# A change to a kernel

A Trainium2 kernel in raw Bass. Each change is traced through the code before it is run; then its result is given, and at the end why.

## The inputs

From the reference program:

~~~python
D_MODEL = 1024
BATCH = 1
SEQ = 256
DEPTH = 2
N_MIXERS = 2
HEAD_DIM = 64
N_HEADS = D_MODEL // HEAD_DIM
N_KV = 4
GQA = N_HEADS // N_KV
ROT_DIM = HEAD_DIM // 4
ROPE_THETA = 500000.0
NORM_EPS = 1e-6
Q_W = N_HEADS * HEAD_DIM
KV_W = N_KV * HEAD_DIM
CMP_LEN = 32
CMP_STRIDE = 16
CMP_HID = 4 * HEAD_DIM
SEL_BLOCK = 64
SEL_COUNT = 8
WINDOW = 256
NSA_Q_BLOCK = 32
NSA_IN = 2 * Q_W + 6 * KV_W + 3 * N_HEADS
MOBA_BLOCK = 256
MOBA_TOPK = 3
MOBA_Q_BLOCK = 8
MOBA_IN = 2 * Q_W + 2 * KV_W
N_A = (DEPTH + 1) // 2
N_B = DEPTH // 2
DEPTH_2 = 1
N_HEADS_A = 8
N_KV_A = 2
GROUP_A = N_HEADS_A // N_KV_A
N_HEADS_B = 8
WINDOW_2 = 128
WIN_BLOCK = 128
T5_BUCKETS = 32
T5_MAX_DIST = 128
GRID_W = 64
NA_ROWS = 8
NA_COLS = 16
PEER_HEADS = 8
PEER_KEYS = 128
N_EXPERTS = PEER_KEYS * PEER_KEYS
PEER_QDIM = 256
PEER_HALF = PEER_QDIM // 2
PEER_TOPK = 16
PEER_CHUNK = 128
EPS = 1e-6
NEG = -1e30
W_QA = N_HEADS_A * HEAD_DIM
W_KVA = N_KV_A * HEAD_DIM
W_B = N_HEADS_B * HEAD_DIM
def setup_inputs(seed=0):
    out = dict(first_inputs(seed))
    for name, value in second_inputs(seed + 1).items():
        if name != "x":
            out[name + "_2"] = value
    return out
def setup_inputs(seed=0):
    import zlib
    import numpy as np
    out = dict(_drawn_inputs(seed))
    spreads = {}
    factors = {'norm_g': 6.432,
     'ada_b': 2.982,
     'nsa_q_norm': 8.0,
     'nsa_k_norm': 8.0,
     'nsa_cmp_pe': 3.628,
     'nsa_cmp_b1': 8.0,
     'nsa_gate_b': 5.795,
     'moba_q_norm': 8.0,
     'moba_k_norm': 8.0,
     'norm1_g_2': 21.429,
     'sink_a_2': 8.0,
     'out_norm_a_2': 44.288,
     'out_norm_b_2': 36.448,
     'final_g_2': 8.618,
     'b_ada_2': 4.033,
     't5_table_2': 8.0,
     'rpb_b_2': 8.0,
     'norm2_g_2': 8.0,
     'w_query_2': 4.751,
     'sub_keys_2': 4.713,
     'u_experts_2': 5.243,
     'v_experts_2': 4.731}
    for name, (base, spread) in spreads.items():
        noise = np.random.default_rng([zlib.crc32(name.encode()), seed]).standard_normal(out[name].shape)
        drawn = base * np.exp(spread * noise) if base else spread * noise
        out[name] = __import__('jax').numpy.asarray(drawn.astype(out[name].dtype))
    for name, factor in factors.items():
        out[name] = (out[name] * factor).astype(out[name].dtype)
    return out
~~~

## The kernel

This version passes the check below. Parts that the changes do not touch are left out, as marked.

~~~python
from contextlib import ExitStack
import numpy as np
import concourse.bass as bass
from concourse import mybir
F32 = mybir.dt.float32
F32R = mybir.dt.float32r
I32 = mybir.dt.int32
U32 = mybir.dt.uint32
ALU = mybir.AluOpType
ACT = mybir.ActivationFunctionType
AX = mybir.AxisListType.X
P = 128
S = 256
NT = S // P
D = 1024
DC = D // P
HD = 64
NH = 16
NKV = 4
GQA = NH // NKV
ROT = HD // 4
HALF = ROT // 2
THETA = 500000.0
EPS = 1e-6
CMP_LEN, CMP_STRIDE = 32, 16
NCMP = (S - CMP_LEN) // CMP_STRIDE + 1
CPAD = 32
CMP_HID = 4 * HD
NPAIR = CMP_LEN * HD // P
NEG = -1e30
FLOOR = -1e29
WT = 512
RING = 3
ARENA = 32768
TOK = 4
FIRST_Z = 48
LEAD = 2
TAIL_Z = 4
HA, HB = 8, 8
KVA = 2
PH, PK, PTOP = 8, 128, 16
BLK = 4
COLS = [("c", 8), ("c_2", 8), ("norm_g", 16), ("ada_b", 48), ("b_ada_2", 48), ("norm1_g_2", 8), ("norm2_g_2", 8),
        ("out_norm_a_2", 4), ("out_norm_b_2", 4), ("nsa_cmp_b1", 4)]
ROWS = [("nsa_q_norm", HD), ("nsa_k_norm", 3 * HD), ("moba_q_norm", HD), ("moba_k_norm", HD), ("nsa_gate_b", 3 * NH),
        ("sink_a_2", HA)]
def offsets(table):
    at, out = 0, {}
    for name, n in table:
        out[name] = (at, at + n)
        at += n
    return out, at
COL_AT, NCOL = offsets(COLS)
ROW_AT, NROW = offsets(ROWS)
class Line:
    def __init__(self, nc, stack, eng, name):
        self.eng, self.sem, self.count, self.seen = eng, stack.enter_context(nc.semaphore(name)), 0, {}
        self.name = name
    def need(self, *marks):
        for m in marks:
            if m is not None and self.seen.get(m[0].name, 0) < m[1]:
                self.eng.wait_ge(m[0], m[1])
                self.seen[m[0].name] = m[1]
    def did(self, inst):
        self.count += 1
        inst.then_inc(self.sem, 1)
        return (self.sem, self.count)
    def last(self):
        return (self.sem, self.count) if self.count else None
class Load:
    def __init__(self, nc, stack, name):
        self.sem, self.n = stack.enter_context(nc.semaphore(name)), 0
    def did(self, inst):
        self.n += 16
        inst.then_inc(self.sem, 16)
        return (self.sem, self.n)
class Bank:
    def __init__(self, tensor):
        self.t, self.free = tensor, None
def program(nc, a, dbg):
    with ExitStack() as st:
        build(nc, st, a, dbg)
def build(nc, st, a, dbg):
    V, A, G, T, Y = (Line(nc, st, e, n) for e, n in (
        (nc.vector, "vec"), (nc.scalar, "act"), (nc.gpsimd, "pool"), (nc.tensor, "pe"), (nc.sync, "sp")))
    ve, ac, po, pe, sy = nc.vector, nc.scalar, nc.gpsimd, nc.tensor, nc.sync
    def sb(name, shape, dt=F32):
        return st.enter_context(nc.sbuf_tensor(name, shape, dt))
    arena = sb("arena", [P, ARENA])
    top = [0]
    def carve(shape, stack, dt=F32):
        n = int(np.prod(shape[1:]))
        at = top[0]
        top[0] = at + n
        assert top[0] <= ARENA, (top[0], ARENA)
        stack.callback(top.__setitem__, 0, at)
        view = arena[0:shape[0], at:at + n]
        if dt != F32:
            view = view.bitcast(dt)
        names = "abcd"[:len(shape) - 1]
        if len(shape) == 2:
            return view
        return view.rearrange(f"p ({' '.join(names)}) -> p {' '.join(names)}", **dict(zip(names, shape[1:])))
    stores = []
    def load(dst, src, name, eng=None):
        return Load(nc, st, name).did((eng or sy).dma_start(dst, src))
    def meet(with_loads=False):
        marks = [e.last() for e in (V, A, G, T)]
        for e in (V, A, G, T) if not with_loads else (V, A, G, T, Y):
            e.need(*[m for m in marks if m is not None])
    banks = [Bank(st.enter_context(nc.psum_tensor(f"bank{i}", [P, 512], F32))) for i in range(8)]
    turn = {"proj": 0, "spare": 0}
    spare_pair = [2]
    def proj_bank():
        b = banks[turn["proj"] % 2]
        turn["proj"] += 1
        return b
    def spare_bank():
        b = banks[spare_pair[0] + turn["spare"] % 2]
        turn["spare"] += 1
        return b
    later = []
    def run_later():
        due = later[:]
        later.clear()
        for work in due:
            work()
# ... lines 128 to 146 left out
    st.callback(layers.close)
    raw_all = sb("raw", [P, 4, D])
    ring = [raw_all[:].rearrange("p a n -> p (a n)")] + [carve([P, DC * WT], layers) for i in range(RING - 1)]
    hT = carve([P, DC, S], layers)
    def col(name, lo=0, hi=None):
        s, e = COL_AT[name]
        return cols[:, s + lo:(e if hi is None else s + hi)]
    def row(name, lo=0, hi=None):
        s, e = ROW_AT[name]
        return rows[:, s + lo:(e if hi is None else s + hi)]
# ... lines 157 to 163 left out
    def stream(src, chunks, width):
        i = streamed[0] % RING
        streamed[0] += 1
        Y.need(slot_free[i])
        tile = ring[i][:, 0:chunks * width].rearrange("p (c n) -> p c n", c=chunks)
        return tile, slot_load[i].did(sy.dma_start(tile, src.rearrange("(c p) n -> p c n", p=P))), i
    m_z = G.did(po.memset(ident[:], 0.0))
    G.need(m_z)
    m_ident = G.did(po.affine_select(out=ident[:], in_=ident[:], compare_op=ALU.not_equal, fill=1.0, base=0,
                                     pattern=[[-1, P]], channel_multiplier=1))
    m_z = G.did(po.memset(causal[:], 0.0))
    m_p = G.did(po.memset(pow_half[:], -0.5))
    m_ones = G.did(po.memset(ones[:], 1.0))
    m_c0 = G.did(po.memset(cmp_mask[:], 0.0))
    G.need(m_z)
    m_causal = G.did(po.affine_select(out=causal[:, P:S], in_=causal[:, P:S], compare_op=ALU.is_ge, fill=NEG, base=0,
                                      pattern=[[-1, P]], channel_multiplier=1))
    G.need(m_c0)
    for t in range(NT):
        m = G.did(po.affine_select(out=cmp_mask[:, t, :], in_=cmp_mask[:, t, :], compare_op=ALU.is_ge, fill=NEG,
                                   base=t * P - (CMP_LEN - 1), pattern=[[-CMP_STRIDE, CPAD]], channel_multiplier=1))
    G.need(m)
    m_cmask = G.did(po.memset(cmp_mask[:, :, NCMP:CPAD], NEG))
    m_iota = G.did(po.iota(iota_k[:], [[1, P]], base=0, channel_multiplier=0, allow_small_or_imprecise_dtypes=True))
    m_pow = m_p
    freq = carve([P, HALF], layers)
    ang = carve([P, 4, NT + 1, HALF], layers)
    posf = carve([P, NT + 1], layers)
    for j in range(HALF):
        m_f = G.did(po.memset(freq[:, j:j + 1], float(np.float32(THETA) ** np.float32(-2.0 * j / ROT))))
    V.need(m_pos)
    m = V.did(ve.tensor_copy(posf[:], pos_i[:]))
# ... lines 196 to 216 left out
    pi32 = 3.1415925
    m = V.did(ve.tensor_scalar(ang[:, 0], ang[:, 0], pi32, -pi32, ALU.min, ALU.max))
    V.need(m)
    m = V.did(ve.scalar_tensor_tensor(out=ang[:, 2], in0=ang[:, 0], scalar=-1.0, in1=ang[:, 0], op0=ALU.mult,
# ... lines 221 to 238 left out
    CHUNKS = 4
# ... lines 240 to 245 left out
    def ask_chunks():
        while chunk_count["asked"] < min(len(chunk_order), chunk_count["used"] + CHUNKS):
            i, (l, j, c) = chunk_count["asked"] % CHUNKS, chunk_order[chunk_count["asked"]]
            src = a["ada_w"][l] if l < 2 else a["w_ada_2"]
            A.need(chunk_free[i])
            chunk_mark[i] = chunk_load[i].did(ac.dma_start(chunk_buf[i], src[c * P:(c + 1) * P, j * WT:(j + 1) * WT]))
            chunk_count["asked"] += 1
    def ada_steps(layer, j):
# ... lines 254 to 294 left out
        def sum_partitions():
# ... lines 296 to 305 left out
            else:
# ... lines 307 to 310 left out
                A.need(acc_read[k], gate_read[gate_of(layer, j)])
                b.free = A.did(ac.activation(gate_row[gate_of(layer, j)][:, half * 512:(half + 1) * 512], b.t[:], ACT.Copy))
            ada_mark[layer, j] = b.free
        later.append(sum_partitions)
    def gate_of(layer, j):
        return 1 if layer == 1 or j >= 6 else 0
# ... lines 317 to 321 left out
    FIRST = fillers[0:4]
    chunk_order = [(*f, c) for f in fillers[4:] if not isinstance(f, str) for c in range(DC)]
    ada_mark = {}
    current = []
    def trickle(n):
        while n > 0:
            if not current:
                if not fillers or isinstance(fillers[0], str):
                    return
                current.append(ada_steps(*fillers.pop(0)))
                next(current[0])
            if next(current[0], "end") == "end":
                current.clear()
            n -= 1
    def ensure(layer, js):
        while any((layer, j) not in ada_mark for j in js):
            trickle(DC)
            run_later()
        return [ada_mark[layer, j] for j in js]
    def row_rstd(dst, src, width, marks, scratch):
        V.need(*marks)
        m = V.did(ve.tensor_tensor_reduce(out=scratch, in0=src, in1=src, scale=1.0, scalar=0.0, op0=ALU.mult,
                                          op1=ALU.add, accum_out=dst))
        V.need(m)
        m = V.did(ve.tensor_scalar(dst, dst, 1.0 / width, EPS, ALU.mult, ALU.add))
        G.need(m, m_pow)
        return G.did(po.tensor_tensor(dst, dst, pow_half[:, 0:1], ALU.pow))
    def to_columns(src, marks, put):
        out = []
        for half in range(2):
            b = spare_bank()
            T.need(b.free, m_ident, *marks)
            for i in range(4):
                c = 4 * half + i
                last = pe.transpose(b.t[:, i * P:(i + 1) * P], src[:, c * P:(c + 1) * P], ident[:])
            b.free = put(half, b.t, T.did(last))
            out.append(b.free)
        return out
# ... lines 360 to 380 left out
        def normalised(t):
            V.need(row_rstd(stat[:, t:t + 1], x[:, t, :], D, [x_mark[t]], xn[t]))
            m_xn[t] = V.did(ve.tensor_scalar(xn[t], x[:, t, :], stat[:, t:t + 1], None, ALU.mult))
        def turn_over(t):
            h_mark[t] = to_columns(xn[t], [m_xn[t]], scaled_columns(t, mod_a, ada[layer][:, shift:shift + DC]))
        def begin():
            V.need(A.last(), G.last())
            normalised(0)
            V.need(*ensure(layer, range(shift // 4, shift // 4 + 4)))
            m_mod = V.did(ve.scalar_tensor_tensor(out=mod_a[:], in0=ada[layer][:, scale:scale + DC], scalar=1.0,
                                                  in1=norm, op0=ALU.add, op1=ALU.mult))
            V.need(m_mod)
            A.need(m_mod)
        def finish():
            h_mark[:] = [None] * NT
            turn_over(0)
            normalised(1)
            later.append(lambda: turn_over(1))
        return begin, finish
    def project(src, width, use, tile=None):
        w, m_w, slot = tile or stream(src, DC, width)
        for t in range(NT):
            b = proj_bank()
            T.need(b.free, m_w, *h_mark[t])
            for c in range(DC):
                last = pe.matmul(b.t[:, 0:width], hT[:, c, t * P:(t + 1) * P], w[:, c, :], start=c == 0,
                                 stop=c == DC - 1)
            slot_free[slot] = m = T.did(last)
            run_later()
            b.free = use(t, b.t[:, 0:width], m)
            trickle(4 if width == WT else 2)
# ... lines 412 to 414 left out
        w, m_w, slot = tile or stream(src, DC, width)
# ... lines 416 to 425 left out
    def head_norm(src, dst, n, g, tab, post, tmp, marks, g_heads=None):
# ... lines 427 to 434 left out
        G.need(m, m_pow)
        m = G.did(po.tensor_tensor(hn[0:np_, 0:n], hn[0:np_, 0:n], pow_half[0:np_, 0:n], ALU.pow))
        V.need(m)
        m_src = V.did(ve.tensor_tensor(d3, s3, hn[0:np_, 0:n].unsqueeze(2).broadcast_to([np_, n, HD]), ALU.mult))
# ... lines 439 to 454 left out
            def turn_over():
                b = spare_bank()
                T.need(b.free, mq, m_ident)
                for i in range(4):
                    last = pe.transpose(b.t[:, i * P:(i + 1) * P], qn[:, i * P:(i + 1) * P], ident[:])
                A.need(T.did(last))
                b.free = A.did(ac.activation(qT[:, 4 * j:4 * j + 4, t * P:(t + 1) * P],
                                             b.t[:].rearrange("p (i n) -> p i n", i=4), ACT.Copy))
# ... lines 463 to 476 left out
            def turn_over():
                b = spare_bank()
                T.need(b.free, mk, m_ident)
                for i in range(NKV):
                    last = pe.transpose(b.t[:, i * P:(i + 1) * P], dup[:, i * P:(i + 1) * P], ident[:])
                A.need(T.did(last))
                b.free = A.did(ac.activation(kT[:, :, t * P:(t + 1) * P], b.t[:].rearrange("p (i n) -> p i n", i=NKV),
                                             ACT.Copy))
# ... lines 485 to 493 left out
    def add_outputs(head, n, v_dims, probs):
        c, half = head // 2, slice(HD * (head % 2), HD * (head % 2) + HD)
        key = (6 + c // 4, head % 2)
        out = banks[key[0]].t[half, (c % 4) * P:(c % 4 + n) * P].rearrange("p (h q) -> p h q", q=P)
        inst = pe.matmul(out, v_dims, probs, start=key not in opened, stop=True, skip_group_check=True)
        opened.add(key)
        return inst
# ... lines 501 to 515 left out
        def of_heads(x, hs):
            return x[:, hs[0]:hs[-1] + 1:2]
# ... lines 518 to 561 left out
        def turned(u):
            t, w, hs, _ = units[u]
            b = banks[4 + u % 2]
            T.need(b.free, m_nm[u])
            for i in range(len(hs) * w // P):
                last = pe.transpose(b.t[:, i * P:(i + 1) * P], soft["probs"][u % 3][:, i * P:(i + 1) * P], ident[:])
            m_tr[u] = T.did(last)
            soft_read["probs"][u % 3] = m_tr[u]
            A.need(m_tr[u], soft_read["probsT"][u % 2])
            b.free = m_cp[u] = A.did(ac.activation(soft["probsT"][u % 2][:], b.t[:], ACT.Copy))
# ... lines 572 to 603 left out
    def times_z(zT):
        def done(t, m):
            V.need(m)
            out = []
            for half in range(2):
                cs, ts = slice(4 * half, 4 * half + 4), slice(t * P, (t + 1) * P)
                out.append(V.did(ve.tensor_tensor(hT[:, cs, ts], banks[6 + half].t[:].rearrange("p (c q) -> p c q", c=4),
                                                  zT[:, cs, ts], ALU.mult)))
            oz_mark[t] = out
            return out
        return done
# ... lines 615 to 645 left out
    def z_cols(zT, j):
        def use(i, ps, m):
            A.need(m)
            return A.did(ac.activation(zT[:, 4 * j + i, :], ps, ACT.Silu))
        return use
    def causal_bias(h, t, w):
        return causal[:, P:S] if w == P else causal[:]
    with ExitStack() as s0:
# ... lines 654 to 678 left out
        m_w2 = load(w2[:], a["nsa_cmp_w2"].rearrange("i (c p) d -> p i c d", p=P), "ld_w2", ac)
        mz1 = G.did(po.memset(hid[:], 0.0))
        mz2 = G.did(po.memset(vbd[:], 0.0))
        def x2_use(i2):
            def use(blk, ps, m):
                V.need(m)
                for g2 in range(2):
                    src = ps[g2 * HD:(g2 + 1) * HD, :].rearrange("p (m u) -> p u m", u=2)
                    for par in range(2):
                        mm = V.did(ve.tensor_copy(x2[par * HD:(par + 1) * HD, 2 * blk + g2, :], src[:, par, :]))
                return mm
            return use
        xpe_mark, xpe_read, hid_mark = [None], [None], [None]
        def cmp_inputs(i):
            lo = NH * HD + i * NKV * HD
            project_cols(w_in[:, lo:lo + NKV * HD], NKV * HD, x2_use(i))
            V.need(V.last(), m_pe, xpe_read[0])
            for g in range(NKV):
                flat = x2[:, g, :]
                for c0 in (0, 8):
                    src = x2[:, g, c0:c0 + 8 * NCMP].rearrange("p (n c) -> p c n", c=8)
                    m = V.did(ve.tensor_tensor(xpe[:, c0:c0 + 8, g, :], src,
                                               pe_sb[:, i, c0:c0 + 8].unsqueeze(2).broadcast_to([P, 8, NCMP]), ALU.add))
            xpe_mark[0] = m
        def cmp_hidden(i):
# ... lines 704 to 712 left out
            for hb in range(2):
                m = A.did(ac.activation(hid[:, hb, :, 0:NCMP],
                                        b.t[:, hb * 64:hb * 64 + NKV * NCMP].rearrange("p (g n) -> p g n", g=NKV),
                                        ACT.Gelu_apprx_tanh, bias=col("nsa_cmp_b1", 2 * i + hb, 2 * i + hb + 1)))
            b.free = hid_mark[0] = m
        cmp_mark = {}
        def cmp_outputs(i):
# ... lines 720 to 725 left out
            if i == 0:
                _, mk = head_norm(b.t[:, 0:HD], kc_n[:, 0:HD], 1, row("nsa_k_norm", 0, HD), NT, 1.0, kc_t[:], [m])
                b.free = mk
                G.need(mk)
                mk = G.did(po.tensor_copy(kc_n[:, HD:2 * HD], kc_n[:, 0:HD]))
                def turn_over():
                    b2 = spare_bank()
                    T.need(b2.free, mk, m_ident)
                    V.need(T.did(pe.transpose(b2.t[:, 0:P], kc_n[:], ident[:])))
                    b2.free = cmp_mark["k"] = V.did(ve.tensor_copy(kcT[:], b2.t[:, 0:P]))
# ... lines 736 to 741 left out
        def keys_values(i):
            lo = NH * HD + (2 + 2 * i) * NKV * HD
            project(w_in[:, lo:lo + WT], WT,
                    kv_tile_use(kTs[i], vs[i], row("nsa_k_norm", (i + 1) * HD, (i + 2) * HD), bufs))
        def queries(j):
            project(w_in[:, j * WT:(j + 1) * WT], WT, q_tile_use(qT, j, row("nsa_q_norm"), qbufs))
        lo = NH * HD + 6 * NKV * HD
        def gate_use(t, ps, m):
            V.need(m, m_rows, A.last())
            m_s = V.did(ve.tensor_tensor(gtmp[:], ps, row("nsa_gate_b"), ALU.add))
            A.need(m_s)
            A.did(ac.activation(gates[:, :, t, :], gtmp[:].rearrange("p (h b) -> p b h", b=3), ACT.Sigmoid))
            return m_s
# ... lines 755 to 772 left out
        def cmp_scores(t):
# ... lines 774 to 789 left out
            V.need(m)
            m = V.did(ve.tensor_reduce(red[:, 0, :], sm3, AX, ALU.max))
            V.need(m)
            m = V.did(ve.tensor_scalar(red[:, 0, :], red[:, 0, :], FLOOR, None, ALU.max))
            V.need(m)
            m = V.did(ve.tensor_tensor(sm3, sm3, red[:, 0, :].unsqueeze(2).broadcast_to([P, NH, CPAD]), ALU.subtract))
            A.need(m)
            m = A.did(ac.activation(sm3, sm3, ACT.Exp))
            V.need(m)
            V.need(V.did(ve.tensor_reduce(red[:, 1, :], sm3, AX, ALU.add)))
            V.need(V.did(ve.tensor_scalar(red[:, 1, :], red[:, 1, :], 1e-30, None, ALU.max)))
            m = V.did(ve.reciprocal(red[:, 2, :], red[:, 1, :]))
            V.need(m)
# ... lines 803 to 808 left out
        def cmp_turned(t):
            T.need(cmp_probs[0], banks[4].free)
            for r in range(GQA):
                last = pe.transpose(banks[4].t[:, r * P:(r + 1) * P],
                                    smc[:, r % 2, NKV * (r // 2):NKV * (r // 2 + 1)].rearrange("p g n -> p (g n)"), ident[:])
            V.need(T.did(last))
            banks[4].free = cmp_copied[t] = V.did(ve.tensor_copy(cmp_pT[:, t], banks[4].t[:].rearrange("p (r q) -> p r q", r=GQA)))
        def cmp_values(t):
            T.need(cmp_copied[t], cmp_mark["v"])
            for par in range(2):
                for g in range(NKV):
                    add_outputs(GQA * g + par, 2, vbd[:, g, :], cmp_pT[:, t, par:GQA:2, :])
        stages = [(cmp_scores, 0), (cmp_turned, 0), (cmp_scores, 1), (cmp_turned, 1)]
        def run_stage(n):
            f, t = stages[n]
            f(t)
            if n + 1 < len(stages):
                later.append(lambda: run_stage(n + 1))
# ... lines 827 to 832 left out
        def branch(i):
            return (lambda h, w: kTs[i][half_of(h), h // GQA, 0:w],
                    lambda h, k: vs[i][:, k, (h // GQA) * HD:(h // GQA + 1) * HD], lambda h: h // GQA, gates[:, i + 1])
# ... lines 836 to 871 left out
    with ExitStack() as s2:
# ... lines 873 to 883 left out
        def q_use(first):
            def use(i, ps, m):
                A.need(m)
                return A.did(ac.activation(qT[:, first + i, :], ps, ACT.Copy, scale=HD ** -0.5))
            return use
        project_cols(w_in[:, 0:wa], wa, q_use(0))
        m_ba = load(bias_a[:], a["bias_a"], "ld_ba", ac)
        def ka_use(i, ps, m):
            V.need(m)
            for g in range(KVA):
                for dup in range(2):
                    mm = V.did(ve.tensor_copy(kaT[dup * HD:(dup + 1) * HD, g, :], ps[g * HD:(g + 1) * HD, :]))
            return mm
        kv_w, *kv_rest = stream(w_in[:, wa:wa + 2 * wk], DC, 2 * wk)
        project_cols(None, wk, ka_use, (kv_w[:, :, 0:wk], *kv_rest))
        def v_use(dst):
            def use(t, ps, m):
                V.need(m)
                return V.did(ve.tensor_copy(dst[:, t, :], ps))
            return use
# ... lines 904 to 907 left out
        def kb_use(i, ps, m):
            V.need(m)
            return V.did(ve.tensor_copy(kbT[:, i, :], ps))
# ... lines 911 to 916 left out
        def bias_of(h, t, w):
            return bias_a[:, h, P * (1 - t):P * (3 - t)] if h < HA else bias_b[:, t, h - HA, :]
# ... lines 919 to 921 left out
        def normed(t, m):
# ... lines 923 to 933 left out
            def sum_squares():
                b = spare_bank()
                T.need(b.free, m_s, m_ones)
                for half in range(2):
                    for c in range(4):
                        last = pe.matmul(b.t[:, half:half + 1], squares[:, 4 * half + c, :], ones[:, 0:1], start=c == 0,
                                         stop=c == 3)
                squares_read[0] = T.did(last)
                V.need(squares_read[0])
                b.free = V.did(ve.tensor_scalar(rstds[:, t, :], b.t[:, 0:2], 1.0 / (HA * HD), EPS, ALU.mult, ALU.add))
                G.need(b.free, m_pow)
                V.need(G.did(po.tensor_tensor(rstds[:, t, :], rstds[:, t, :], pow_half[:, 0:2], ALU.pow)))
            later.append(sum_squares)
            return oz_mark[t]
# ... lines 948 to 956 left out
        gated_out(a["w_out_2"], 2, s2, begin, lambda t, half: rstds[:, t, half:half + 1])
        assert not fillers
        if "x3" in dbg:
            Y.need(*x_mark)
            stores.append(load(dbg["x3"].rearrange("(t p) d -> p t d", p=P), x[:], "st_x3"))
        finish()
        run_later()
        meet()
    split = {}
    for name in ("u", "v"):
        split[name] = [[sb(f"{name}_{part}{k}", [P, D], F32R) for k in range(2)] for part in ("hi", "lo")]
    h_hi, h_lo = sb("h_hi", [P, DC, S], F32R), sb("h_lo", [P, DC, S], F32R)
    a_hi, a_lo = ([sb(f"a_{part}{k}", [P, S], F32R) for k in range(2)] for part in ("hi", "lo"))
    zpast = [gate_row[0][:, k * S:(k + 1) * S] for k in range(2)]
    def new_sem(name):
        return st.enter_context(nc.semaphore(name))
    s_uhi, s_ulo, s_vhi, s_vlo, s_z, s_gelu, s_a, s_out, s_link = (
        new_sem(n) for n in ("s_uhi", "s_ulo", "s_vhi", "s_vlo", "s_z", "s_gelu", "s_a", "s_out", "s_link"))
    for e, s in ((ac, s_uhi), (po, s_ulo), (ac, s_vhi), (ve, s_vlo), (pe, s_z), (ac, s_gelu), (ve, s_a), (pe, s_out), (ve, s_link)):
        e.sem_inc(s, 2)
    mat = arena[:, 0:PK * S].rearrange("p (e t) -> p e t", e=PK)
    zbank, outb = banks[0:2], banks[4:8]
    quad = [(split[n][0][k][:], split[n][1][k][:]) for n in ("u", "v") for k in range(2)]
    s_quad = [new_sem(f"s_load_quad{k}") for k in range(4)]
    def z_product(b, slot, k):
        pe.wait_ge(s_ulo, b + 3)
        pe.wait_ge(s_gelu, b + 1)
        u_hi, u_lo = (quad[slot][x].rearrange("p (c e) -> p c e", c=DC) for x in range(2))
        n = 0
        for c in range(DC):
            for u, h in ((u_hi, h_hi), (u_hi, h_lo), (u_lo, h_hi)):
                last = pe.matmul(zbank[k].t[:, 0:S], u[:, c, :], h[:, c, :], start=n == 0, stop=n == 3 * DC - 1)
                n += 1
        last.then_inc(s_z, 1)
    def out_matmuls(b, k, slot):
        pe.wait_ge(s_vlo, b + 3)
        pe.wait_ge(s_a, b + 3)
        for t in range(NT):
            for n, (x, y) in enumerate(((a_hi, 0), (a_hi, 1), (a_lo, 0))):
                for h in range(2):
                    last = pe.matmul(outb[2 * t + h].t[:], x[k][:, t * P:(t + 1) * P],
                                     quad[slot][y][:, h * 512:(h + 1) * 512], start=b == 0 and n == 0,
                                     stop=b == PK - 1 and n == 2, skip_group_check=True)
        last.then_inc(s_out, 1)
    def split_a(b, k, src):
        ve.wait_ge(s_out, b + 1)
        ve.tensor_copy(a_hi[k][:], src).then_inc(s_link, 1)
        ve.wait_ge(s_link, b + 3)
        ve.tensor_tensor(a_lo[k][:], src, a_hi[k][:].bitcast(F32), ALU.subtract).then_inc(s_a, 1)
    def quad_load(b, slot):
        if not isinstance(b, int):
            sy.wait_ge(s_ulo, b - 1)
        sy.dma_start(raw_all[:, slot, :], a["u"][bass.ds(b, 1)].rearrange("o p n -> (o p) n")).then_inc(s_quad[slot], 16)
    def quad_split(b, turn, slot):
        ac.wait_ge(s_quad[slot], turn * 16 + 16)
        if not isinstance(b, int):
            ac.wait_ge(s_z, b - 1)
        ac.activation(quad[slot][0], raw_all[:, slot, :], ACT.Copy).then_inc(s_uhi, 1)
        po.wait_ge(s_uhi, b + 3)
        po.tensor_tensor(quad[slot][1], raw_all[:, slot, :], quad[slot][0].bitcast(F32), ALU.subtract).then_inc(s_ulo, 1)
    with ExitStack() as s3:
        V.need(*[m for ms in h_mark for m in ms])
        m_hh = V.did(ve.tensor_copy(h_hi[:], hT[:]))
        V.need(m_hh)
        m_hl = V.did(ve.tensor_tensor(h_lo[:], hT[:], h_hi[:].bitcast(F32), ALU.subtract))
        top[0] = max(top[0], FIRST_Z * S)
        qsT = carve([P, 2 * PH, S], s3)
        keysT = carve([P, 2 * PH, PK], s3)
        sc = carve([P, NT, 2 * PH, PK], s3)
        sc2 = carve([P, 2, PK], s3)
        top_v, top_f = (carve([P, NT, PH, 2, PTOP], s3) for _ in range(2))
        top_i = carve([P, NT, PH, 2, PTOP], s3, U32)
        cand, eq = (qsT[:, 8 * x:8 * x + 8, :].rearrange("p (h) (i j) -> p h i j", j=PTOP) for x in range(2))
        cand2 = carve([P, 2, PTOP * PTOP], s3)
        best = carve([P, PH, PTOP], s3)
        best_i = carve([P, PH, PTOP], s3, U32)
        rank_u = carve([P, 2, PH, PTOP], s3, U32)
        rank = carve([P, 2, PH, PTOP], s3)
        hk = carve([P, NT, 3, PH, PTOP], s3)
        weight = carve([P, NT, PH, PTOP], s3)
        gsum = carve([P, PH], s3)
        m_keys = load(keysT, a["keysT"], "ld_keys", ac)
        def top16(src, work, vals, idx, marks):
            V.need(V.last(), *marks)
            m = V.did(ve.max(vals[:, 0:8], src))
            V.need(m)
            V.did(ve.max_index(idx[:, 0:8], vals[:, 0:8], src))
            m = V.did(ve.match_replace(work, vals[:, 0:8], src, -3.4e38))
            V.need(m)
            m = V.did(ve.max(vals[:, 8:16], work))
            V.need(m)
            return V.did(ve.max_index(idx[:, 8:16], vals[:, 8:16], work))
        m_scored = []
        def scores(j, m_q):
            for t in range(NT):
                b = banks[2 + t]
                T.need(b.free, m_q, m_keys)
                for i in range(4):
                    hh = 4 * j + i
                    last = pe.matmul(b.t[:, i * PK:(i + 1) * PK], qsT[:, hh, t * P:(t + 1) * P], keysT[:, hh, :],
                                     start=True, stop=True)
                m = T.did(last)
                m_scored[:] = [m]
                A.need(m)
                b.free = m_sc = A.did(ac.activation(sc[:, t, 4 * j:4 * j + 4, :], b.t[:].rearrange("p (i n) -> p i n", i=4),
                                                    ACT.Copy))
                for hh in range(4 * j, 4 * j + 4):
                    top16(sc[:, t, hh, :], sc2[:, hh % 2, :], top_v[:, t, hh // 2, hh % 2, :], top_i[:, t, hh // 2, hh % 2, :],
                          [m_sc])
        for j in range(4):
            def use(i, ps, m, j=j):
                A.need(m)
                return A.did(ac.activation(qsT[:, 4 * j + i, :], ps, ACT.Copy))
            project_cols(a["w_query_2"][:, j * WT:(j + 1) * WT], WT, use)
            later.append(lambda j=j, m_q=A.last(): scores(j, m_q))
        Y.need(slot_free[0])
        for k in range(4):
            quad_load(k, k)
        run_later()
        for k in range(4):
            quad_split(k, 0, k)
        for e in (T, Y, A, G):
            e.need(m_hl, T.last(), A.last())
        def kept_block(i, k, ahead):
            b = i * 4 + k
            z_product(b, k, k % 2)
            ac.wait_ge(s_z, b + 3)
            ac.activation(mat[:, bass.ds(b, 1), :].rearrange("p o t -> p (o t)"), zbank[k % 2].t[:, 0:S],
                          ACT.Gelu_apprx_tanh).then_inc(s_gelu, 1)
            if ahead:
                if isinstance(b, int):
                    sy.wait_ge(s_ulo, b + 3)
                    ac.wait_ge(s_z, b + 3)
                quad_load(b + 4, k)
                quad_split(b + 4, i + 1, k)
        with nc.Fori(0, FIRST_Z // 4 - 1, engines=(mybir.EngineType.SP, mybir.EngineType.Activation, mybir.EngineType.Pool,
                                                   mybir.EngineType.PE)) as i:
            for k in range(4):
                kept_block(i, k, True)
        for k in range(4):
            kept_block(FIRST_Z // 4 - 1, k, k < 3)
        for t in range(NT):
            V.need(V.last())
# ... lines 1100 to 1113 left out
                                           iota_k[:, 0:PTOP].unsqueeze(1).unsqueeze(1).broadcast_to([P, PH, PTOP, PTOP]),
                                           ALU.is_equal))
                V.need(m)
                m = V.did(ve.tensor_tensor(eq, eq, top_f[:, t, :, side, :].unsqueeze(2).broadcast_to([P, PH, PTOP, PTOP]),
                                           ALU.mult))
                V.need(m)
                m = V.did(ve.tensor_reduce(hk[:, t, side], eq, AX, ALU.add))
            V.need(m)
            m = V.did(ve.tensor_tensor(weight[:, t], best, best[:, :, 0:1].broadcast_to([P, PH, PTOP]), ALU.subtract))
        A.need(m)
        m = A.did(ac.activation(weight, weight, ACT.Exp))
        for t in range(NT):
            V.need(m, V.last())
            mm = V.did(ve.tensor_reduce(gsum, weight[:, t], AX, ALU.add))
            V.need(mm)
            mm = V.did(ve.reciprocal(gsum, gsum))
            V.need(mm)
            mm = V.did(ve.tensor_tensor(hk[:, t, 2], weight[:, t], gsum.unsqueeze(2).broadcast_to([P, PH, PTOP]), ALU.mult))
            b = banks[2 + t]
            T.need(mm, b.free)
            for i in range(3):
                last = pe.transpose(b.t[:, i * P:(i + 1) * P], hk[:, t, i].rearrange("p h k -> p (h k)"), ident[:])
            mm = T.did(last)
            V.need(mm)
            b.free = V.did(ve.tensor_copy(hkT[:, :, t * P:(t + 1) * P], b.t[:, 0:3 * P].rearrange("p (i n) -> p i n", i=3)))
        if "hk" in dbg:
            Y.need(V.last())
            stores.append(load(dbg["hk"], hkT[:], "st_hk"))
            V.need(stores[-1])
        m_hkT = V.last()
    layers.close()
    n_group = S // TOK
    s_one, s_weighted, s_gm, s_gc, s_gx, s_past = (
        new_sem(n) for n in ("s_one", "s_weighted", "s_gate_mm", "s_gate_copy", "s_gate_mul", "s_past"))
    one_hot = split["v"][0][1][:].rearrange("p (k j n) -> p k j n", k=2, j=TOK)
    weighted = raw_all[:, 3, :].rearrange("p (k j n) -> p k j n", k=2, j=TOK)
    iota_w = iota_k[:].unsqueeze(1).broadcast_to([P, TOK, P])
    z_before = [FIRST_Z + LEAD + (g + 1) * (PK - FIRST_Z - LEAD - TAIL_Z) // n_group for g in range(n_group)]
    def u_slot(b):
        return (b - FIRST_Z) % 3
    def u_next(b):
        if b >= PK:
            return
        slot = u_slot(b)
        sy.wait_ge(s_ulo, b)
        quad_load(b, slot)
        turn = FIRST_Z // 4 + (b - FIRST_Z) // 3
        ac.wait_ge(s_z, b)
        quad_split(b, turn, slot)
    def gate_bank(g):
        return banks[2 + g % 6]
    def one_hots(g):
        k = g % 2
        if g == 0:
            ve.wait_ge(s_ulo, FIRST_Z + 2)
            ve.wait_ge(s_z, FIRST_Z + 2)
        if g >= 2:
            ve.wait_ge(s_gm, g - 1)
        ve.tensor_tensor(one_hot[:, k], iota_w, hkT[:, 0, g * TOK:(g + 1) * TOK].unsqueeze(2).broadcast_to([P, TOK, P]),
                         ALU.is_equal).then_inc(s_one, 1)
        for j in range(TOK):
            t = g * TOK + j
            last = ve.tensor_scalar(weighted[:, k, j, :], iota_k[:], hkT[:, 1, t:t + 1], hkT[:, 2, t:t + 1], ALU.is_equal,
                                    ALU.mult)
        last.then_inc(s_weighted, 1)
    def gate_matmuls(g):
        pe.wait_ge(s_one, g + 1)
        pe.wait_ge(s_weighted, g + 1)
        if g >= 6:
            pe.wait_ge(s_gc, g - 5)
            pe.wait_ge(s_gx, g - 5)
        for j in range(TOK):
            last = pe.matmul(gate_bank(g).t[:, j * P:(j + 1) * P], one_hot[:, g % 2, j, :].bitcast(F32),
                             weighted[:, g % 2, j, :], start=True, stop=True)
        last.then_inc(s_gm, 1)
    def gates_of(g, lo, hi):
        return gate_bank(g).t[:].rearrange("p (k e) -> p e k", k=TOK)[:, lo:hi, :], mat[:, lo:hi, g * TOK:(g + 1) * TOK]
    def gate_copy(g):
        src, dst = gates_of(g, z_before[g], PK)
        ac.wait_ge(s_gm, g + 1)
        ac.activation(dst, src, ACT.Copy).then_inc(s_gc, 1)
    def gate_multiply(g):
        src, dst = gates_of(g, 0, z_before[g])
        ve.wait_ge(s_gelu, z_before[g] + 2)
        ve.wait_ge(s_gc, g + 1)
        ve.tensor_tensor(dst, src, dst, ALU.mult).then_inc(s_gx, 1)
    past_count, zpast_used = [0], [0, 0]
    def gelus(b, done):
        k = b % 2
        ac.wait_ge(s_z, b + 3)
        if done:
            ac.wait_ge(s_past, zpast_used[k])
            last = ac.activation(zpast[k][:, 0:done], zbank[k].t[:, 0:done], ACT.Gelu_apprx_tanh)
        if done < S:
            last = ac.activation(mat[:, b, done:S], zbank[k].t[:, done:S], ACT.Gelu_apprx_tanh)
        last.then_inc(s_gelu, 1)
    def past_multiply(b, done):
        k = b % 2
        if done:
            ve.wait_ge(s_gelu, b + 3)
            ve.tensor_tensor(mat[:, b, 0:done], mat[:, b, 0:done], zpast[k][:, 0:done], ALU.mult).then_inc(s_past, 1)
            past_count[0] += 1
            zpast_used[k] = past_count[0]
    ac.wait_ge(*m_hkT)
    po.wait_ge(*m_hkT)
    for b in range(FIRST_Z, FIRST_Z + LEAD):
        z_product(b, u_slot(b), b % 2)
        gelus(b, 0)
        u_next(b + 3)
    one_hots(0)
    one_hots(1)
    for g in range(n_group):
        done = g * TOK
        for b in range(z_before[g - 1] if g else FIRST_Z + LEAD, z_before[g]):
            z_product(b, u_slot(b), b % 2)
            gelus(b, done)
            u_next(b + 3)
            past_multiply(b, done)
        gate_matmuls(g)
        gate_copy(g)
        gate_multiply(g)
        if g + 2 < n_group:
            one_hots(g + 2)
    s_vquad = [new_sem(f"s_load_vquad{k}") for k in range(4)]
    V_ORDER = (3, 1, 2, 0)
    def last_u(slot):
        return max(b for b in range(FIRST_Z, PK) if u_slot(b) == slot)
    def v_load(b):
        slot = V_ORDER[b % 4]
        if b >= 4:
            sy.wait_ge(s_vlo, b - 1)
        elif slot == 3:
            sy.wait_ge(s_gm, n_group)
        else:
            sy.wait_ge(s_ulo, last_u(slot) + 3)
        sy.dma_start(raw_all[:, slot, :], a["v"][b]).then_inc(s_vquad[slot], 16)
    def v_hi(b):
        slot = V_ORDER[b % 4]
        ac.wait_ge(s_vquad[slot], 16 * (b // 4) + 16)
        if b >= 4:
            ac.wait_ge(s_out, b - 1)
        elif slot == 3:
            ac.wait_ge(s_gm, n_group)
        else:
            ac.wait_ge(s_z, last_u(slot) + 3)
        ac.activation(quad[slot][0], raw_all[:, slot, :], ACT.Copy).then_inc(s_vhi, 1)
    def v_lo(b):
        slot = V_ORDER[b % 4]
        ve.wait_ge(s_vhi, b + 3)
        ve.tensor_tensor(quad[slot][1], raw_all[:, slot, :], quad[slot][0].bitcast(F32), ALU.subtract).then_inc(s_vlo, 1)
    v_load(0)
    for b in range(PK - TAIL_Z, PK):
        z_product(b, u_slot(b), b % 2)
        gelus(b, S)
        u_next(b + 3)
        past_multiply(b, S)
    for b in range(1, 3):
        v_load(b)
    for b in range(3):
        v_hi(b)
        v_lo(b)
    for e in (ve, pe):
        e.wait_ge(s_gx, n_group)
        e.wait_ge(s_gc, n_group)
    ve.wait_ge(s_past, past_count[0])
    split_a(0, 0, mat[:, 0, :])
    for b in range(PK):
        if b + 3 < PK:
            v_load(b + 3)
            v_hi(b + 3)
            v_lo(b + 3)
        if b + 1 < PK:
            split_a(b + 1, (b + 1) % 2, mat[:, b + 1, :])
        out_matmuls(b, b % 2, V_ORDER[b % 4])
    for e in (ve, ac, pe):
        e.wait_ge(s_out, PK + 2)
    tmp = arena[:, 0:D]
    final_slot = V_ORDER[(PK - 4) % 4]
    sy.wait_ge(s_vlo, PK - 4 + 3)
    final_g = raw_all[:, final_slot, :]
    m_fg = load(final_g, a["final_g"].broadcast_to([P, D]), "ld_final_g")
    V.need(*[m for m in (A.last(),) if m])
    for t in range(NT):
        V.need(V.last())
        for h in range(2):
            m = V.did(ve.tensor_tensor(tmp[:, h * 512:(h + 1) * 512], outb[2 * t + h].t[:],
                                       gate_row[1][:, h * 512:(h + 1) * 512], ALU.mult))
        V.need(m)
        m = V.did(ve.tensor_tensor(x[:, t, :], x[:, t, :], tmp, ALU.add))
        m = row_rstd(stat[:, t:t + 1], x[:, t, :], D, [m], tmp)
        V.need(m, m_fg)
        m = V.did(ve.scalar_tensor_tensor(out=x[:, t, :], in0=x[:, t, :], scalar=stat[:, t:t + 1],
# ... lines 1306 to 1308 left out
    for m in stores:
        sy.wait_ge(*m)
def t5_buckets(rel):
    half, exact = 16, 8
    n = np.abs(rel)
    nf = np.maximum(n, 1).astype(np.float32)
    large = exact + (np.log(nf / np.float32(exact)) / np.float32(np.log(128 / exact)) * np.float32(half - exact)).astype(np.int32)
    return np.where(rel > 0, half, 0) + np.where(n < exact, n, np.minimum(large, half - 1))
DEBUG = {}
def kernel(**inputs):
# ... lines 1319 to 1328 left out
    arrays["pos"] = _np.stack([pos[:P], pos[P:], _np.tile(cpos, NKV)], axis=1)
# ... lines 1330 to 1347 left out
    arrays["bias_b"] = bb.reshape(HB, NT, P, S).transpose(2, 1, 0, 3)
    arrays["keysT"] = f["sub_keys_2"][0].reshape(2 * PH, PK, P).transpose(2, 0, 1)
    arrays["u"] = f["u_experts_2"][0].reshape(PK, PK, DC, P).transpose(1, 3, 2, 0).reshape(PK, P, D)
    arrays["v"] = f["v_experts_2"][0].reshape(PK, PK, D).transpose(1, 0, 2)
    arrays["final_g"] = f["final_g_2"][None, :]
    arrays["ada_b"] = f["ada_b"]
# ... lines 1354 to 1356 left out
    aps = {k: nc.dram_tensor(f"in_{k}", v.shape, _mybir.dt.from_np(v.dtype), kind="ExternalInput").ap()
           for k, v in arrays.items()}
    aps["out"] = nc.dram_tensor("out", (S, D), F32, kind="ExternalOutput").ap()
    dbg = {k: nc.dram_tensor(f"dbg_{k}", s, F32, kind="ExternalOutput").ap() for k, s in DEBUG.items()}
# ... lines 1361 to 1364 left out
~~~

## The check

Each version is built for the chip and then run in the instruction-level simulator with its race detector on. The run must end, and the outputs must be finite and agree with the reference within bounds. A version can fail by a data race, a semaphore race, a deadlock, NaN or inf, wrong values, a read of memory that it has not written, or a refusal by the build. The simulator fills memory that was never written with NaN and refuses most reads of bytes that still belong to an earlier tile.

## Change 1, to the kernel above

~~~diff
--- before.py
+++ after.py
@@ -33,8 +33,8 @@
 RING = 3
 ARENA = 32768
 TOK = 4
-FIRST_Z = 48
-LEAD = 2
+FIRST_Z = 40
+LEAD = 4
 TAIL_Z = 4
 HA, HB = 8, 8
 KVA = 2
@@ -978,8 +978,15 @@
     zbank, outb = banks[0:2], banks[4:8]
     quad = [(split[n][0][k][:], split[n][1][k][:]) for n in ("u", "v") for k in range(2)]
     s_quad = [new_sem(f"s_load_quad{k}") for k in range(4)]
+    LAG = FIRST_Z + LEAD + 3
+    s_ulo_late = new_sem("s_ulo_late")
+    def u_lo_ready(engine, b):
+        if isinstance(b, int) and b >= LAG:
+            engine.wait_ge(s_ulo_late, b - LAG + 1)
+        else:
+            engine.wait_ge(s_ulo, b + 3)
     def z_product(b, slot, k):
-        pe.wait_ge(s_ulo, b + 3)
+        u_lo_ready(pe, b)
         pe.wait_ge(s_gelu, b + 1)
         u_hi, u_lo = (quad[slot][x].rearrange("p (c e) -> p c e", c=DC) for x in range(2))
         n = 0
@@ -1014,12 +1021,35 @@
         ac.activation(quad[slot][0], raw_all[:, slot, :], ACT.Copy).then_inc(s_uhi, 1)
         po.wait_ge(s_uhi, b + 3)
         po.tensor_tensor(quad[slot][1], raw_all[:, slot, :], quad[slot][0].bitcast(F32), ALU.subtract).then_inc(s_ulo, 1)
+    def u_slot(b):
+        return (b - FIRST_Z) % 3
+    def u_fetch(b):
+        slot = u_slot(b)
+        u_lo_ready(sy, b - 3)
+        quad_load(b, slot)
+        ac.wait_ge(s_quad[slot], (FIRST_Z // 4 + (b - FIRST_Z) // 3) * 16 + 16)
+        ac.wait_ge(s_z, b)
+        ac.activation(quad[slot][0], raw_all[:, slot, :], ACT.Copy).then_inc(s_uhi, 1)
+    def pool_u_lo(b):
+        slot = u_slot(b)
+        po.wait_ge(s_uhi, b + 3)
+        po.tensor_tensor(quad[slot][1], raw_all[:, slot, :], quad[slot][0].bitcast(F32), ALU.subtract).then_inc(s_ulo, 1)
+    def vector_u_lo(b):
+        slot = u_slot(b)
+        ve.wait_ge(s_uhi, b + 3)
+        ve.tensor_tensor(quad[slot][1], raw_all[:, slot, :], quad[slot][0].bitcast(F32), ALU.subtract).then_inc(s_ulo_late, 1)
+    def lead_block(b):
+        z_product(b, u_slot(b), b % 2)
+        ac.wait_ge(s_z, b + 3)
+        ac.activation(mat[:, b, :], zbank[b % 2].t[:, 0:S], ACT.Gelu_apprx_tanh).then_inc(s_gelu, 1)
+        u_fetch(b + 3)
+        pool_u_lo(b + 3)
     with ExitStack() as s3:
         V.need(*[m for ms in h_mark for m in ms])
         m_hh = V.did(ve.tensor_copy(h_hi[:], hT[:]))
         V.need(m_hh)
         m_hl = V.did(ve.tensor_tensor(h_lo[:], hT[:], h_hi[:].bitcast(F32), ALU.subtract))
-        top[0] = max(top[0], FIRST_Z * S)
+        top[0] = max(top[0], (FIRST_Z + LEAD) * S)
         qsT = carve([P, 2 * PH, S], s3)
         keysT = carve([P, 2 * PH, PK], s3)
         sc = carve([P, NT, 2 * PH, PK], s3)
@@ -1129,6 +1159,8 @@
             mm = V.did(ve.reciprocal(gsum, gsum))
             V.need(mm)
             mm = V.did(ve.tensor_tensor(hk[:, t, 2], weight[:, t], gsum.unsqueeze(2).broadcast_to([P, PH, PTOP]), ALU.mult))
+            for k in range(2):
+                lead_block(FIRST_Z + 2 * t + k)
             b = banks[2 + t]
             T.need(mm, b.free)
             for i in range(3):
@@ -1149,17 +1181,6 @@
     weighted = raw_all[:, 3, :].rearrange("p (k j n) -> p k j n", k=2, j=TOK)
     iota_w = iota_k[:].unsqueeze(1).broadcast_to([P, TOK, P])
     z_before = [FIRST_Z + LEAD + (g + 1) * (PK - FIRST_Z - LEAD - TAIL_Z) // n_group for g in range(n_group)]
-    def u_slot(b):
-        return (b - FIRST_Z) % 3
-    def u_next(b):
-        if b >= PK:
-            return
-        slot = u_slot(b)
-        sy.wait_ge(s_ulo, b)
-        quad_load(b, slot)
-        turn = FIRST_Z // 4 + (b - FIRST_Z) // 3
-        ac.wait_ge(s_z, b)
-        quad_split(b, turn, slot)
     def gate_bank(g):
         return banks[2 + g % 6]
     def one_hots(g):
@@ -1215,11 +1236,6 @@
             past_count[0] += 1
             zpast_used[k] = past_count[0]
     ac.wait_ge(*m_hkT)
-    po.wait_ge(*m_hkT)
-    for b in range(FIRST_Z, FIRST_Z + LEAD):
-        z_product(b, u_slot(b), b % 2)
-        gelus(b, 0)
-        u_next(b + 3)
     one_hots(0)
     one_hots(1)
     for g in range(n_group):
@@ -1227,7 +1243,9 @@
         for b in range(z_before[g - 1] if g else FIRST_Z + LEAD, z_before[g]):
             z_product(b, u_slot(b), b % 2)
             gelus(b, done)
-            u_next(b + 3)
+            u_fetch(b + 3)
+            if b + 2 >= LAG:
+                vector_u_lo(b + 2)
             past_multiply(b, done)
         gate_matmuls(g)
         gate_copy(g)
@@ -1238,6 +1256,7 @@
     V_ORDER = (3, 1, 2, 0)
     def last_u(slot):
         return max(b for b in range(FIRST_Z, PK) if u_slot(b) == slot)
+    assert [last_u(k) for k in V_ORDER[1:]] == [PK - 3, PK - 2, PK - 1]
     def v_load(b):
         slot = V_ORDER[b % 4]
         if b >= 4:
@@ -1245,7 +1264,7 @@
         elif slot == 3:
             sy.wait_ge(s_gm, n_group)
         else:
-            sy.wait_ge(s_ulo, last_u(slot) + 3)
+            u_lo_ready(sy, last_u(slot))
         sy.dma_start(raw_all[:, slot, :], a["v"][b]).then_inc(s_vquad[slot], 16)
     def v_hi(b):
         slot = V_ORDER[b % 4]
@@ -1261,29 +1280,42 @@
         slot = V_ORDER[b % 4]
         ve.wait_ge(s_vhi, b + 3)
         ve.tensor_tensor(quad[slot][1], raw_all[:, slot, :], quad[slot][0].bitcast(F32), ALU.subtract).then_inc(s_vlo, 1)
-    v_load(0)
-    for b in range(PK - TAIL_Z, PK):
-        z_product(b, u_slot(b), b % 2)
-        gelus(b, S)
-        u_next(b + 3)
-        past_multiply(b, S)
-    for b in range(1, 3):
+    z_product(PK - 4, u_slot(PK - 4), 0)
+    gelus(PK - 4, S)
+    u_fetch(PK - 1)
+    vector_u_lo(PK - 2)
+    past_multiply(PK - 4, S)
+    for b in range(3):
         v_load(b)
-    for b in range(3):
-        v_hi(b)
-        v_lo(b)
+    z_product(PK - 3, u_slot(PK - 3), 1)
+    gelus(PK - 3, S)
+    v_hi(0)
+    vector_u_lo(PK - 1)
     for e in (ve, pe):
         e.wait_ge(s_gx, n_group)
         e.wait_ge(s_gc, n_group)
+    split_a(0, 0, mat[:, 0, :])
+    past_multiply(PK - 3, S)
+    z_product(PK - 2, u_slot(PK - 2), 0)
+    gelus(PK - 2, S)
+    v_hi(1)
+    v_lo(0)
+    past_multiply(PK - 2, S)
+    z_product(PK - 1, u_slot(PK - 1), 1)
+    gelus(PK - 1, S)
+    v_hi(2)
+    v_lo(1)
+    past_multiply(PK - 1, S)
+    v_lo(2)
     ve.wait_ge(s_past, past_count[0])
-    split_a(0, 0, mat[:, 0, :])
     for b in range(PK):
         if b + 3 < PK:
             v_load(b + 3)
             v_hi(b + 3)
-            v_lo(b + 3)
         if b + 1 < PK:
             split_a(b + 1, (b + 1) % 2, mat[:, b + 1, :])
+        if b + 3 < PK:
+            v_lo(b + 3)
         out_matmuls(b, b % 2, V_ORDER[b % 4])
     for e in (ve, ac, pe):
         e.wait_ge(s_out, PK + 2)
~~~

### Trace

1. The diff in order.
   - Constants: `FIRST_Z` 48→40, `LEAD` 2→4.
   - New `LAG` (47), semaphore `s_ulo_late` and `u_lo_ready`, used in `z_product`.
   - `u_slot` moves up. `u_next` is replaced by `u_fetch` plus `pool_u_lo` or `vector_u_lo`. `lead_block` is new.
   - The arena floor for s3 becomes `(FIRST_Z + LEAD) * S`.
   - Four lead blocks move into the routing loop, ahead of the `hk` transposes.
   - `po.wait_ge(*m_hkT)` and the old lead loop go.
   - The group loop gains `vector_u_lo(b + 2)`.
   - An assert on `last_u` is added, and `v_load` waits through `u_lo_ready`.
   - The tail is interleaved. In the last loop `split_a` moves before `v_lo`.

2. Arena. `mat` spans 128*256 = 32768 columns. The floor is 44*256 = 11264, and lead blocks 40..43 write 10240..11263, below every s3 carve. The s3 carves sum to about 14,300 columns, so counted from the floor the end would be near 25,600, and it fits unless the layers top is far higher. Could the lead writes hit live layer data? The old kept blocks overwrote 0..12287 even earlier, behind the same `e.need(m_hl, T.last(), A.last())`, so nothing below 11264 was live then. Block 44 is the first above that floor. Its gelu on ScalarE follows `ac.wait_ge(*m_hkT)`, which covers the last routing copy and the transposes it needed.

3. Kept blocks. The last group is `i` = 9, b = 36..39, and it loads 40, 41, 42 into slots 0, 1, 2; `u_slot` agrees. Block 40 waits `s_quad` for 10*16+16 = 176, which is 11 loads of slot 0 (0,4,..,36,40). `u_fetch(43)` waits (10+1)*16+16 = 192, the twelfth. Block 47 in slot 1 waits (10+2)*16+16 = 208: loads 1,5,..,37 are ten, then 41, 44, 47 make 13. The counts agree.

4. Who makes each low part? `lead_block(40..43)` issues `pool_u_lo(43..46)`. In the groups, `z_before[g]` = 44 + (g+1)*80//64: 45, 46, 47, 49, ..., 124. Block 44 fetches 47, and its b+2 = 46 is skipped. Block 45 does `vector_u_lo(47)`. Block 123 fetches 126 and does 125. The tail fetches 127 and does 126 and 127. No block is missed or done twice.
   - `s_ulo` starts at 2, so block 46 brings it to 49, matching b+3. `s_ulo_late` reaches 1 at block 47 and 81 at block 127, matching b-46. Each has one incrementing engine after the initial `sem_inc`.
   - The register-valued b in the loop takes the `s_ulo` branch, as before.

5. Buffer reuse for block b. SP waits for the low part of b-3, the last reader of the raw slot. ScalarE waits for the load and for `s_z` ≥ b, which means product b-3 is finished. VectorE waits `s_uhi` ≥ b+3, so it inherits both before writing `quad[slot][1]`. For b = 47 the previous low part was GpSimd's 44 in slot 1, and product 44 waited on it. The operands are the same F32 and F32R views in SBUF that `v_lo` already gives VectorE.

6. Lead blocks. Product 40 waits `s_ulo` ≥ 43 and `s_gelu` ≥ 41; block 39's gelu leaves 42. Product 43 needs GpSimd's low part, which needs `hi(43)` and load 43, all issued in `lead_block(40)`. Does a ring close with routing? ScalarE has already issued the `weight` exp, and VectorE waits on nothing in a lead block except the transposes queued behind the products. No cycle exists. Banks 0 and 1 stay apart from the transposes' 2 and 3.

7. Removed waits. GpSimd touches no memory that overlaps routing: its four instructions use raw and quad slots 0..2. PE loses an indirect order: old product 50 waited for a gelu behind `m_hkT`, while new products 44 and 45 wait only for gelus 42 and 43. Can gate matmul 1 write bank 3 while VectorE still copies `hkT` for t=1? It waits `s_one` ≥ 2, raised by a later VectorE instruction. The Trainium skill's PSUM page calls VectorE's queue strict FIFO, and increments fire on completion. The checked code already depends on that order: three of four `weighted` writes carry no increment. Bank 2's copy was additionally waited by `V.need(m, V.last())` at t=1.

8. Does VectorE read `hkT` fresh? Groups 0 and 1 read tokens 0..7, from the t=0 copy already waited. Token 128 comes at g=32, after VectorE has waited `s_gc`, incremented by ScalarE after `m_hkT`. `one_hots(0)` waits 42 on `s_ulo` and `s_z`, exactly block 39, the last user of quad and raw slot 3.

9. Group loop progress. At block b, VectorE waits for hi(b+2), issued on ScalarE at block b-1. That needs load b+2, which needs low part b-1, issued on VectorE at block b-3. `past_multiply(b)` waits for gelu b, whose product needs low part b, already queued at b-2. `gate_multiply(63)` needs gelu 123. The chain runs backward in program order throughout.

10. Tail. u slots: 125→1, 126→2, 127→0, so the assert holds. ScalarE order is gelu 124, hi 127, gelu 125, `v_hi(0)`, gelu 126, `v_hi(1)`, gelu 127, `v_hi(2)`. `v_hi(1)` waits `s_z` ≥ 128 (product 125) and `v_hi(2)` ≥ 129 (product 126). `v_hi(0)` waits `s_gm` ≥ 64 before replacing `one_hot`, and `v_load(0)` waits the same before replacing `weighted`.
    - VectorE order is low 126, past 124, low 127, the gate waits, `split_a(0)`, past 125, `v_lo(0)`, past 126, `v_lo(1)`, past 127, `v_lo(2)`. Apart from `split_a(0)`, each waits on ScalarE work whose own waits lie earlier. `gelus(127)` uses the `s_past` count of past 125, already emitted.
    - PE's `s_gx` wait before product 126 needs no gelu later than 123.
    - `split_a(0)` reads `mat[:, 0, :]` after `s_gx` and `s_gc` reach 64; block 0 is not among the past products. The `s_past` wait still precedes every later split.

11. Last loop. `split_a(b+1)` waits `s_out` ≥ b+2, which is out(b-1), and that needs `v_lo(b-1)`, issued long before. `v_lo(b+3)` follows `v_hi(b+3)`, which waits for the same out(b-1). At b=0, `s_out` = 2 suffices, and `v_load(3)` waits for low part 127. `final_slot` is 3, and `s_vlo` ≥ 127 is `v_lo(124)`.

12. Weighing. Semaphore counts, slots and coverage agree from first to last trip. The riskiest new access is gate matmul 1 into bank 3 after the `hkT` copy, closed by `pe.wait_ge(s_one, g + 1)` with VectorE's in-order completion. The next is lead gelu 43 below the s3 carves, closed by `top[0] = max(top[0], (FIRST_Z + LEAD) * S)`. The left-out routing lines carry a small residual risk. The forecast is a pass.

Verdict before the run: it passes the check (chance of passing: 90 in 100).

### Result

The version passed the check. It also gave the right result on a Trainium2 chip.

## Why change 1 passed

A near version failed with a semaphore race:

~~~text
SemaphoreRace: DVE (I-5786) increments semaphore 123:s_ulo from 49 to 50 and is not ordered after SP (I-5781)'s wait for it >= 48, which can be met by Pool (I-5644) (incremented it to 48) and also by this update: on hardware the wait may pass after either.
~~~

From that version to this one:

~~~diff
--- before.py
+++ after.py
@@ -979,6 +979,13 @@
     quad = [(split[n][0][k][:], split[n][1][k][:]) for n in ("u", "v") for k in range(2)]
     s_quad = [new_sem(f"s_load_quad{k}") for k in range(4)]
+    LAG = FIRST_Z + LEAD + 3
+    s_ulo_late = new_sem("s_ulo_late")
+    def u_lo_ready(engine, b):
+        if isinstance(b, int) and b >= LAG:
+            engine.wait_ge(s_ulo_late, b - LAG + 1)
+        else:
+            engine.wait_ge(s_ulo, b + 3)
     def z_product(b, slot, k):
-        pe.wait_ge(s_ulo, b + 3)
+        u_lo_ready(pe, b)
         pe.wait_ge(s_gelu, b + 1)
         u_hi, u_lo = (quad[slot][x].rearrange("p (c e) -> p c e", c=DC) for x in range(2))
@@ -1019,5 +1026,5 @@
     def u_fetch(b):
         slot = u_slot(b)
-        sy.wait_ge(s_ulo, b)
+        u_lo_ready(sy, b - 3)
         quad_load(b, slot)
         ac.wait_ge(s_quad[slot], (FIRST_Z // 4 + (b - FIRST_Z) // 3) * 16 + 16)
@@ -1031,5 +1038,5 @@
         slot = u_slot(b)
         ve.wait_ge(s_uhi, b + 3)
-        ve.tensor_tensor(quad[slot][1], raw_all[:, slot, :], quad[slot][0].bitcast(F32), ALU.subtract).then_inc(s_ulo, 1)
+        ve.tensor_tensor(quad[slot][1], raw_all[:, slot, :], quad[slot][0].bitcast(F32), ALU.subtract).then_inc(s_ulo_late, 1)
     def lead_block(b):
         z_product(b, u_slot(b), b % 2)
@@ -1230,6 +1237,4 @@
             zpast_used[k] = past_count[0]
     ac.wait_ge(*m_hkT)
-    ve.wait_ge(s_ulo, FIRST_Z + LEAD + 2)
-    lag = FIRST_Z + LEAD + 3
     one_hots(0)
     one_hots(1)
@@ -1240,5 +1245,5 @@
             gelus(b, done)
             u_fetch(b + 3)
-            if b + 2 >= lag:
+            if b + 2 >= LAG:
                 vector_u_lo(b + 2)
             past_multiply(b, done)
@@ -1260,5 +1265,5 @@
             sy.wait_ge(s_gm, n_group)
         else:
-            sy.wait_ge(s_ulo, last_u(slot) + 3)
+            u_lo_ready(sy, last_u(slot))
         sy.dma_start(raw_all[:, slot, :], a["v"][b]).then_inc(s_vquad[slot], 16)
     def v_hi(b):
~~~

The easiest place to break is the handover of low parts from GpSimd (up to block 46) to VectorE (from block 47). `s_ulo` starts at 2, so block b brings it to b + 3: block 45 gives 48, 46 gives 49, 47 gives 50. In the near version `vector_u_lo` also raised `s_ulo`. The message's pair is the SP wait of `u_fetch(48)`, `sy.wait_ge(s_ulo, b)`, the only SP wait on `s_ulo` for 48, against `vector_u_lo(47)`. That VectorE instruction needs `s_uhi` at 50, hence load 47, but nothing in load 48. Its update is therefore not ordered after SP's wait, nor, since load 47 and the high part of 47 wait only for the low part and the product of block 44, after GpSimd's increment to 48.

Meeting 48 through VectorE while GpSimd still reads block 45 would let load 48 overwrite raw slot 2 (not run). The removed `ve.wait_ge(s_ulo, FIRST_Z + LEAD + 2)` waits only for 46, block 43.

Here `.then_inc(s_ulo_late, 1)` keeps VectorE off `s_ulo`, and `if isinstance(b, int) and b >= LAG:` sends waits for blocks 47 to 127 to values 1 to 81. `u_lo_ready(sy, b - 3)` for load 48 still asks `s_ulo` for 48, which after the initial increment only GpSimd can supply. The deciding rule is behind the message: an increment that could also meet a wait must be ordered after that wait or after the increments that the wait counted.

The trace in hindsight. Step 4 decides the case: 46 brings `s_ulo` to 49, 47 brings `s_ulo_late` to 1, 127 to 81, and each semaphore has one incrementing engine after the initial `sem_inc`. It does not say what a shared semaphore would have broken, and step 12 ranks the bank 3 write as riskiest instead. Recounts of steps 3, 5, 9, 10 and 11 agree with the code. Step 2 leans partly on what the old kept blocks overwrote, and the full arena top rests on left-out lines; the sum of the s3 carves, 14,344 columns, is right. The pass settles for the checker the doubts over arena space, `hkT` order and the tail; the correct result on the chip was given separately.

To carry over. When the producer of a counted series moves partway from one engine to another, check for every wait near the handover whether the new engine's increments can also meet it. If they are ordered neither after the wait nor after the increments that it counts, a separate semaphore with its own count, with every waiter redirected at the same block, closes it.
